# A change to a kernel

A Trainium2 kernel in Tile. Each change is traced through the code before it is run; then its result is given, and at the end why.

## The inputs

From the reference program:

~~~python
D_MODEL = 1024
BATCH = 1
SEQ = 512
DEPTH = 2
HEAD_DIM = 64
FOX_HEADS = 8
NSA_HEADS = 8
NSA_KV_HEADS = 2
NSA_GROUP = NSA_HEADS // NSA_KV_HEADS
CMP_BLOCK = 32
CMP_STRIDE = 16
CMP_HIDDEN = 4 * HEAD_DIM
SEL_BLOCK = 64
SEL_TOPK = 16
WINDOW = 512
Q_BLOCK = 128
ROPE_THETA = 500000.0
ROPE_DIM = HEAD_DIM // 4
D_FF = 4 * D_MODEL
RMS_EPS = 1e-6
FORGET_BIAS_INIT = 3.0
FORCE_SCORE = 1e6
NEG_BIG = -1e30
FOX_W = FOX_HEADS * HEAD_DIM
NSA_W = NSA_HEADS * HEAD_DIM
KV_W = NSA_KV_HEADS * HEAD_DIM
SPLITS = (FOX_W, FOX_W, FOX_W, FOX_HEADS, NSA_W, 6 * KV_W, 3 * NSA_HEADS, D_MODEL, D_MODEL)
D_IN = sum(SPLITS)
kernel_name = 'hybrid_fox_nsa_block'
_drawn_inputs = setup_inputs
def setup_inputs(seed: int = 0) -> dict:
    key = jax.random.key(seed)
    ks = jax.random.split(key, 17)
    f32 = jnp.float32
    nrm = lambda k, shape, fan_in: jax.random.normal(k, shape, f32) * fan_in ** -0.5
    return {
        'x': jax.random.normal(ks[0], (BATCH, SEQ, D_MODEL), f32),
        'norm_mix': 1.0 + 0.02 * jax.random.normal(ks[1], (DEPTH, D_MODEL), f32),
        'w_in': nrm(ks[2], (DEPTH, D_MODEL, D_IN), D_MODEL),
        'b_forget': FORGET_BIAS_INIT + 0.1 * jax.random.normal(ks[3], (DEPTH, FOX_HEADS), f32),
        'cmp_pos': 0.02 * jax.random.normal(ks[4], (DEPTH, 2, CMP_BLOCK, HEAD_DIM), f32),
        'cmp_w1': nrm(ks[5], (DEPTH, 2, CMP_BLOCK * HEAD_DIM, CMP_HIDDEN), CMP_BLOCK * HEAD_DIM),
        'cmp_b1': 0.02 * jax.random.normal(ks[6], (DEPTH, 2, CMP_HIDDEN), f32),
        'cmp_w2': nrm(ks[7], (DEPTH, 2, CMP_HIDDEN, HEAD_DIM), CMP_HIDDEN),
        'cmp_b2': 0.02 * jax.random.normal(ks[8], (DEPTH, 2, HEAD_DIM), f32),
        'w_o_fox': nrm(ks[9], (DEPTH, FOX_W, D_MODEL), FOX_W),
        'w_o_nsa': nrm(ks[10], (DEPTH, NSA_W, D_MODEL), NSA_W),
        'w_out': nrm(ks[11], (DEPTH, D_MODEL, D_MODEL), D_MODEL),
        'norm_mlp': 1.0 + 0.02 * jax.random.normal(ks[12], (DEPTH, D_MODEL), f32),
        'w_up': nrm(ks[13], (DEPTH, D_MODEL, D_FF), D_MODEL),
        'w_down': 0.5 * nrm(ks[14], (DEPTH, D_FF, D_MODEL), D_FF),
        'norm_final': 1.0 + 0.02 * jax.random.normal(ks[15], (D_MODEL,), f32),
    }
def setup_inputs(seed=0):
    import zlib
    import numpy as np
    out = dict(_drawn_inputs(seed))
    spreads = {}
    factors = {'norm_mix': 6.233,
     'b_forget': 3.511,
     'cmp_pos': 8.0,
     'cmp_b1': 8.0,
     'cmp_b2': 7.141,
     'norm_mlp': 3.565,
     'norm_final': 2.855}
    for name, (base, spread) in spreads.items():
        noise = np.random.default_rng([zlib.crc32(name.encode()), seed]).standard_normal(out[name].shape)
        drawn = base * np.exp(spread * noise) if base else spread * noise
        out[name] = __import__('jax').numpy.asarray(drawn.astype(out[name].dtype))
    for name, factor in factors.items():
        out[name] = (out[name] * factor).astype(out[name].dtype)
    return out
~~~

## The kernel

This version passes the check below. Parts that the changes do not touch are left out, as marked.

~~~python
from collections import deque
from contextlib import ExitStack
import numpy as np
import concourse.bacc as bacc
import concourse.bass as bass
import concourse.tile as tile
from concourse import mybir
from concourse.bass_utils import run_bass_kernel_spmd
F32 = mybir.dt.float32
F32R = mybir.dt.float32r
AF = mybir.ActivationFunctionType
OP = mybir.AluOpType
AX = mybir.AxisListType
L = 2
D = 1024
T = 512
KT = D // 128
NB = T // 128
# ... lines 19 to 44 left out
def constants():
# ... lines 46 to 55 left out
    t["cmask"] = np.where(ok, 0.0, NEG).astype(np.float32).reshape(128, 128)
    t["rowv"] = (q >= 31).astype(np.float32)
    cc, cs = rope_tables(np.arange(32) * 16 + 31)
    t["ccmp"] = np.concatenate([cc, cc], axis=1)
    t["scmp"] = np.concatenate([cs, cs], axis=1)
    return t
def col_blocks(w):
    k, m = w.shape
    return np.ascontiguousarray(w.reshape(k // 128, 128, m // 128, 128).transpose(2, 1, 0, 3))
def row_chunks(w):
    return np.ascontiguousarray(w.reshape(4, 2, 128, w.shape[1]).transpose(0, 2, 1, 3))
# ... lines 67 to 73 stand in the diff
        for p in range(4):
            order += [C_KA + 128 * p, C_QA + 128 * p]
        order += [C_KC, C_VC, C_KS, C_KW] + [C_QB + 128 * p for p in range(4)]
        order += [C_GA + 128 * m for m in range(8)] + [C_GB + 128 * m for m in range(8)]
        cols = np.concatenate([np.arange(c, c + 128) for c in order])
        wb.append(col_blocks(w[:, cols]))
        wva.append(row_chunks(w[:, C_VA:C_VA + 512]))
        g2 = np.concatenate([w[:, C_VS:C_VS + 128], w[:, C_VW:C_VW + 128],
                             w[:, C_F:C_F + 8], w[:, C_G:C_G + 24]], axis=1)
        wg2.append(row_chunks(g2))
        both = []
        for name in ("w_o_fox", "w_o_nsa"):
            b = col_blocks(a[name][l])
            both.append(b.reshape(4, 2, 128, 4 * 128).transpose(0, 2, 1, 3))
# ... lines 88 to 96 stand in the diff
        s["b2k"] = np.tile(a["cmp_b2"][l, 0], 2)[:, None]
        for n, i in (("pos_k", 0), ("pos_v", 1)):
            s[n] = a["cmp_pos"][l, i].reshape(16, 2, 64).transpose(1, 2, 0).reshape(128, 16)
        k2 = a["cmp_w2"][l, 0].reshape(2, 128, 64).transpose(1, 0, 2)
        s["w2k"] = np.concatenate([k2, k2], axis=2).reshape(128, 256)
        s["w2v"] = a["cmp_w2"][l, 1].reshape(2, 128, 64).transpose(1, 0, 2).reshape(128, 128)
        s["bf"] = np.broadcast_to(a["b_forget"][l], (128, 8))
        s["b2v"] = np.broadcast_to(a["cmp_b2"][l, 1], (128, 64))
# ... lines 105 to 112 stand in the diff
    d["gain"] = np.ascontiguousarray(np.stack(gains).reshape(5 * 8, 128).T, dtype=np.float32)
    cq, sq = rope_tables(np.arange(T))
    d["rope"] = np.ascontiguousarray(np.stack([cq, sq], axis=1))
    return d
def run(*gens):
    for g in gens:
        for _ in g:
            pass
class Body:
    def __init__(self, ctx, tc, nc, a):
        self.tc, self.nc, self.a = tc, nc, a
        P = lambda name, bufs, **kw: ctx.enter_context(tc.tile_pool(name=name, bufs=bufs, **kw))
        self.cp = P("cp", 1)
        self.sb = P("sb", 1)
# ... lines 127 to 139 stand in the diff
            self.nc.sync.dma_start(raw[:, :n], src)
            self.loaded.append((raw, src, n))
    def convert(self):
        nc = self.nc
        if not self.loaded:
            self.fetch()
        if not self.loaded:
            return
        raw, src, n = self.loaded.popleft()
        if self.spots:
            h, lo = self.spots.popleft()
        else:
            h = self.t("wh", [128, 1024], F32R)
            lo = self.t("wl", [128, 1024], F32R)
        nc.scalar.copy(h[:, :n], raw[:, :n])
        nc.vector.tensor_tensor(lo[:, :n], raw[:, :n], h[:, :n].bitcast(F32), op=OP.subtract)
        self.split.append((h, lo, src, n))
        self.fetch()
    def weights(self, src, n=1024):
        if not self.split:
            self.convert()
        h, lo, s, m = self.split.popleft()
        assert str(s) == str(src) and m == n, (s, src, n)
        return h, lo
    def ahead(self):
        if not self.split:
            self.convert()
    spots = ()
    raws = deque()
    def gemm(self, ps, w, k0, xs, ks=8, start=True, stop=True):
        h, lo = w
        mm = self.nc.tensor.matmul
        for i in range(ks):
            xh, xl = xs[i]
            c = slice((k0 + i) * 128, (k0 + i + 1) * 128)
            mm(ps, h[:, c], xh, start=start and i == 0, stop=False)
            mm(ps, h[:, c], xl, start=False, stop=False)
            mm(ps, lo[:, c], xh, start=False, stop=stop and i == ks - 1)
            if i == self.LEAD:
                self.ahead()
            if i % 2 == 1:
                yield
    LEAD = 1
    def block(self, src, xs, done, tag="mm"):
        w = self.weights(src)
        ps = self.p(tag)
        yield from self.gemm(ps, w, 0, xs)
        done(ps)
    def make_u(self, x, g, k):
        nc = self.nc
        h = self.t("uh", [128, T], F32R)
        lo = self.t("ul", [128, T], F32R)
        nc.scalar.activation(h, x, AF.Copy, scale=g[:, k:k + 1])
        nc.vector.scalar_tensor_tensor(lo, x, g[:, k:k + 1], h.bitcast(F32), op0=OP.mult, op1=OP.subtract)
        return h, lo
    def sumsq(self, x, acc, last=False):
        nc = self.nc
        n = x.shape[-1]
        s = self.t("tmp", [128, T], name="sq")[:, :n]
# ... lines 199 to 208 left out
        (nc.vector if last else nc.gpsimd).tensor_tensor(o, s, acc[0], op=OP.add)
# ... lines 210 to 212 left out
    def rstd(self, acc, tags=("O", "O"), wait=iter(()), exp=True, copy=True):
        nc = self.nc
        n = acc[0].shape[-1] // 128
        ps = self.p(tags[0])
# ... lines 217 to 230 left out
        for _ in range(2):
            next(wait, None)
        ps = self.p(tags[1])[:, :128 * n]
# ... lines 234 to 238 left out
        R = self.t("r", [128, T], name="R")[:, :128 * n]
        nc.scalar.copy(R, ps)
        return R, rc
    def token_proj(self, srcs, n, banks, u):
        mm = self.nc.tensor.matmul
        for c in range(4):
            first = len(srcs[c]) == 2
            parts = []
            for j in range(2):
                if len(u) <= 2 * c + j:
                    self.first_u(u, 2 * c + j)
                if first:
                    h, lo = self.weights(srcs[c][j], n)
                    parts.append((h[:, :n], lo[:, :n]))
            if not first:
                h, lo = self.weights(srcs[c][0], 2 * n)
# ... lines 255 to 257 left out
            for j in range(2):
                uh, ul = u[2 * c + j]
                h, lo = parts[j]
                first, last = c == 0 and j == 0, c == 3 and j == 1
# ... lines 262 to 269 left out
    def roped(self, ps):
        nc = self.nc
        sh = self.t("tmp", [128, T])
# ... lines 273 to 276 left out
        nc.vector.tensor_tensor(o, o, sh, op=OP.add)
# ... lines 278 to 282 left out
    def hilo(self, x, scale):
        nc = self.nc
        hl = self.t("hl", [128, 2, T], F32R)
# ... lines 286 to 288 left out
    def k_pair(self, x, fox=None):
        hl = self.hilo(x, 1.0)
# ... lines 291 to 299 left out
    def q_pair(self, x, fox=False):
        hl = self.hilo(x, 0.125)
# ... lines 302 to 347 left out
    def transposes(self, u):
# ... lines 349 to 351 left out
        for g in range(3):
            ps = self.p("PT")
            if g < 2:
                todo = [(i, g) for i in range(g, NB)]
            else:
                todo = [(3, 3), (2, 2), (3, 2)]
# ... lines 358 to 361 left out
            lo = self.t("t2", [128, T], F32R, name="ptl")
# ... lines 363 to 366 left out
    def values(self, u):
# ... lines 368 to 373 left out
        last = u.get("last", True)
        todo = [(0, 0, 0, 512), (1, 1, 0, 384), (2, 2, 128, 256), (3, 2, 0, 128)]
# ... lines 376 to 389 left out
    def out_pair(self, o):
        nc = self.nc
        h = self.t("oh", [128, T], F32R)
        lo = self.t("ol", [128, T], F32R)
# ... lines 394 to 420 left out
    def compress(self, kc, vc, small, l):
        nc, a = self.nc, self.a
        A = []
        for x, pos in ((kc, "pos_k"), (vc, "pos_v")):
            t = [self.t("t2", [128, 8, 2, 32], name="ca") for _ in range(2)]
            v = x.rearrange("p (n j r) -> p r j n", j=8, r=2)
            for half in range(2):
# ... lines 428 to 430 left out
                for h in range(2):
                    for r in range(2):
                        copy = nc.scalar.copy if half else nc.vector.tensor_copy
# ... lines 434 to 438 left out
        def load(c):
            for i in range(2 if c < 8 else 0):
                raw = self.t(("oh", "ol")[i], [128, T], name="w1")
                nc.sync.dma_start(raw, a["w1"][l, i, c].rearrange("p j m -> p (j m)"))
                loaded.append(raw)
# ... lines 444 to 473 left out
        nc.scalar.activation(x3, x3, AF.Tanh, scale=float(np.sqrt(2.0 / np.pi)))
        G = self.t("tmp", [128, 4, 64], name="G")
        nc.vector.scalar_tensor_tensor(G, x3, 1.0, g, op0=OP.add, op1=OP.mult)
        G = G.rearrange("p (c i) n -> p c i n", c=2)
# ... lines 478 to 483 left out
        ps = self.p("S")
# ... lines 485 to 494 left out
        sh = self.t("tmp", [128, 64])
# ... lines 496 to 511 left out
    def cmp_probs(self, hk, q2):
# ... lines 513 to 522 left out
        for b in range(NB):
            sl = slice(b * 128, (b + 1) * 128)
# ... lines 525 to 546 left out
        for b in range(NB):
            sl = slice(b * 128, (b + 1) * 128)
# ... lines 549 to 560 left out
    def setup(self):
# ... lines 562 to 569 left out
        self.kcz = self.cp.tile([128, 2, 2, 224], F32R, name="kcz")
        nc.gpsimd.memset(self.kcz.bitcast(F32), 0.0)
        self.vz = self.cp.tile([128, 2, 2, 128], F32R, name="vz")
        nc.gpsimd.memset(self.vz.bitcast(F32), 0.0)
    def forget(self, z):
        nc = self.nc
        f = [self.t("s32", [128, 32], name="f") for _ in range(5)]
        e, s, s2, p, m = f
        nc.vector.scalar_tensor_tensor(e, z, -1.0, z, op0=OP.mult, op1=OP.min)
        nc.scalar.activation(e, e, AF.Exp)
        nc.vector.tensor_scalar(s, e, 2.0, None, op0=OP.add)
        nc.vector.reciprocal(s, s)
        nc.vector.tensor_mul(s, s, e)
        nc.vector.tensor_mul(s2, s, s)
        nc.vector.tensor_scalar(p, s2, 1.0 / 15, None, op0=OP.mult)
        for c in (13, 11, 9, 7, 5, 3):
            nc.vector.scalar_tensor_tensor(p, p, 1.0 / c, s2, op0=OP.add, op1=OP.mult)
        nc.vector.scalar_tensor_tensor(p, p, 1.0, s, op0=OP.add, op1=OP.mult)
        nc.vector.tensor_scalar(m, z, 0.0, None, op0=OP.min)
        nc.vector.scalar_tensor_tensor(p, p, 2.0, m, op0=OP.mult, op1=OP.subtract)
        ps = self.p("S")
        for b in range(NB):
            lg = p[:, b * 8:(b + 1) * 8]
            s = slice(b * 128, (b + 1) * 128)
# ... lines 594 to 596 left out
        nc.scalar.copy(self.CC[0:8], ps[:8])
        nc.vector.tensor_sub(self.CC[32:40], ps[:8], self.CC[0:8].bitcast(F32))
    BUFS.update(th=1, s32=5, gates=1, z=1)
    def bank(self):
        return self.p(self.turn_tag())
    def turn_tag(self):
        self.turn += 1
        return ("mm", "S", "PT", "O")[self.turn % 4]
    turn = -1
    def order(self, l):
        a = self.a
        flat = lambda ap: ap.rearrange("p k c -> p (k c)")
        wb = [flat(a["wb"][l, i]) for i in range(32)]
        for c in range(4):
            s = a["wva"][l, c]
            if l == 0 and c == 0:
                yield from ((s[:, j], 512) for j in range(2))
            else:
                yield flat(s), 1024
        yield from ((flat(a["wg2"][l, c]), 576) for c in range(4))
        for i in (0, 1, 2, 3, 8, 9, 4, 5, 6, 7, 10, 12, 13, 11):
            yield wb[i], 1024
        wo = [[flat(a["wo"][l, f, m]) for m in range(4)] for f in range(2)]
        for m in range(8):
            yield wb[16 + m], 1024
            if m % 2 == 1:
                yield wo[0][m // 2], 1024
            if m in (1, 3):
                yield wb[14 + m // 2], 1024
        yield from ((wb[24 + m], 1024) for m in range(8))
# ... lines 627 to 634 stand in the diff
        va = [self.p(t) for t in ("S", "S", "PT", "PT")]
        src = [[a["wva"][l, c].rearrange("p j m -> p (j m)")] for c in range(4)]
        if l == 0:
            src[0] = [a["wva"][l, 0][:, j] for j in range(2)]
        g = self.token_proj(src, 512, va, u)
        for _ in range(6 if l else 8):
            next(g)
        self.R, self.rc = R, rc = self.rstd(self.acc, ("O", "O"), wait=g)
        run(g)
        small = self.small
        g2 = [self.p(t) for t in ("mm", "mm", "O", "O")]
        g = self.token_proj([[a["wg2"][l, c].rearrange("p j m -> p (j m)")] for c in range(4)], 288, g2, u)
        VF = []
        for b in range(NB):
            v = self.t("va", [128, 8, 128], F32R, name="vf")
            pv = va[b].rearrange("p (h d) -> p h d", h=8)
            nc.scalar.activation(v[:, :, :64], pv, AF.Copy, scale=rc[:, b:b + 1])
            nc.vector.scalar_tensor_tensor(v[:, :, 64:], pv, rc[:, b:b + 1], v[:, :, :64].bitcast(F32),
                                           op0=OP.mult, op1=OP.subtract)
            VF.append(v)
        run(g)
# ... lines 656 to 658 left out
        rch = self.t("s4", [128, NB], name="rch")
        nc.vector.tensor_scalar(rch, rc, 0.5, None, op0=OP.mult)
        for b in range(NB):
            pv = g2[b][:, :256].rearrange("p (h d) -> p h d", h=4)
            r = rc[:, b:b + 1]
            nc.vector.scalar_tensor_tensor(z[:, b], g2[b][:, 256:264], r, small[:, OFF["bf"]:OFF["bf"] + 8],
                                           op0=OP.mult, op1=OP.add)
            nc.scalar.activation(th[:, b], g2[b][:, 264:288], AF.Tanh, scale=rch[:, b:b + 1])
            nc.scalar.activation(VN[:, b, :, :64], pv, AF.Copy, scale=r)
            nc.vector.scalar_tensor_tensor(VN[:, b, :, 64:], pv, r, VN[:, b, :, :64].bitcast(F32),
                                           op0=OP.mult, op1=OP.subtract)
        self.gates = gt = self.t("gates", [128, NB, 3, 8])
        nc.vector.tensor_scalar(gt, th.rearrange("p b (h c) -> p b c h", c=3), 0.5, 0.5, op0=OP.mult, op1=OP.add)
        for b in range(NB):
            nc.vector.tensor_scalar(gt[:, b, 0], gt[:, b, 0], self.const("rowv")[:, b:b + 1], None, op0=OP.mult)
        self.CRS = self.t("crs", [128, 2, T])
        nc.sync.dma_start(self.CRS, a["rope"])
        for i in range(2):
            nc.gpsimd.tensor_tensor(self.CRS[:, i], self.CRS[:, i], R, op=OP.mult)
        self.forget(z.rearrange("p b h -> p (b h)"))
        st = {}
        def proj(i, key, fn, tag="mm"):
            def done(ps):
                st[key] = fn(ps)
            return self.block(wb[i], u, done, tag)
        def fox_unit(h):
            p, e = divmod(h, 2)
            un = dict(q=lambda: st["qa", p][0][:, e], qx=lambda: st["qa", p][1][e], k=lambda: st["ka", p][:, e], O=[None],
                      ready=lambda: ("qa", p) in st and ("ka", p) in st,
                      v=lambda b: VF[b][:, h])
            def after():
                if e == 0:
                    st["oa", p] = self.t("tmp2", [128, T], name="o")
                self.out_half(un["O"][0], st["oa", p], e)
# ... lines 693 to 735 left out
        def half(kind, m, w):
            xs = ya if kind == 0 else yb
# ... lines 738 to 740 left out
        def gate_tanh(ps, tag="tmp"):
            s = self.t(tag, [128, T], name="gate")
            nc.vector.tensor_mul(s, ps, R)
            nc.scalar.activation(s, s, AF.Tanh, scale=0.5)
            return s
        def gated(m0):
            for m in (m0, m0 + 1):
                yield from proj(16 + m, ("ga", m), gate_tanh)
            w = self.weights(a["wo"][l, 0, m0 // 2].rearrange("p i c -> p (i c)"))
            for m in (m0, m0 + 1):
                yield from half(0, m, w)
                nc.vector.scalar_tensor_tensor(MA[m // 2][:, m % 2], st["ga", m], 1.0, st["y"],
                                               op0=OP.add, op1=OP.mult)
        def fill2():
            yield from beside(cmp_gen(0), gated(0))
            yield from qproj(2)
            yield from gated(2)
            yield from qproj(3)
            yield from beside(cmp_gen(1), gated(4))
            yield from gated(6)
            for m in range(8):
                yield from proj(24 + m, ("gb", m), lambda ps: gate_tanh(ps, ("oh", "ol")[m % 2]))
# ... lines 763 to 767 left out
        yb = [st["ob", p] for p in range(4)]
        mixed = []
        def mix():
            y = MA[len(mixed) // 2][:, len(mixed) % 2]
            h = self.t("oh", [128, T], F32R)
            lo = self.t("ol", [128, T], F32R)
            nc.scalar.activation(h, y, AF.Copy, scale=0.5)
            nc.vector.scalar_tensor_tensor(lo, y, 0.5, h.bitcast(F32), op0=OP.mult, op1=OP.subtract)
            mixed.append((h, lo))
        for m in range(8):
            if m % 2 == 0:
                w = self.weights(a["wo"][l, 1, m // 2].rearrange("p i c -> p (i c)"))
            run(half(1, m, w))
            t, y = st["gb", m], MA[m // 2][:, m % 2]
            nc.vector.scalar_tensor_tensor(t, t, 1.0, st["y"], op0=OP.add, op1=OP.mult)
# ... lines 783 to 787 left out
        x = [self.t("t2", [128, T], name="x") for _ in range(KT)]
# ... lines 789 to 791 left out
        gm = self.gain[:, 16 * l + 8:16 * l + 16]
        u = []
        for m in range(8):
            ps = self.bank()
            w = self.weights(a["wout"][l, m].rearrange("p k c -> p (k c)"))
            run(self.gemm(ps, w, 0, mixed))
            nc.vector.tensor_add(x[m], x[m], ps)
            u.append(self.make_u(x[m], gm, m))
            acc = self.sumsq(x[m], acc, m == 7)
        return self.mlp(l, x, u, acc, gm)
# ... lines 802 to 881 stand in the diff
        nc, a = self.nc, self.a
        n = T // 2
        spots = []
        for _ in range(2):
            t = self.t("kd", [128, 2, 1024], F32R, name="wkd")
            spots.append((t[:, 0], t[:, 1]))
        for tag in ("va", "va", "q2"):
            spots.append(tuple(self.t(tag, [128, 1024], F32R, name="w" + tag) for _ in range(2)))
        t = self.t("vn", [128, 2, 1024], F32R, name="wvn")
        spots.append((t[:, 0], t[:, 1]))
        spots = deque(spots)
        self.spots = spots
        ws = []
        xs = [[(h[:, s], lo[:, s]) for h, lo in acts] for s in (slice(0, n), slice(n, T))]
        def weigh():
            ws.append(self.weights(wdn[len(ws)].rearrange("p k c -> p (k c)")))
        def products(f, m):
            if f == 0 and m:
                weigh()
            ps = self.bank()[:, :n]
            if f == 0 and m == 0:
                weigh()
                yield from self.gemm(ps, ws[0], 0, xs[f][:7], ks=7, stop=False)
                p1 = self.bank()[:, :n]
                weigh()
                yield from self.gemm(p1, ws[1], 0, xs[f][:7], ks=7, stop=False)
                yield from self.gemm(ps, ws[0], 7, xs[f][7:], ks=1, start=False)
                add(f, 0, ps)
                yield from self.gemm(p1, ws[1], 7, xs[f][7:], ks=1, start=False)
                add(f, 1, p1)
            else:
                yield from self.gemm(ps, ws[m], 0, xs[f])
                add(f, m, ps)
        def add(f, m, ps):
# ... lines 916 to 918 left out
            nc.scalar.activation(xm, xm, AF.Copy, scale=self.gain[:, 32 + m:33 + m])
        def out(f, wait):
            R, _ = self.rstd(acc[f], (self.turn_tag(), self.turn_tag()), wait=wait, exp=False, copy=f == 0)
            for k, w in ((0, 1), (1, 1), (2, 2), (4, 2), (6, 2)):
                y = self.t("t2", [128, 2, n], name="y")[:, :w]
                for j in range(w):
                    eng = nc.gpsimd if f == 0 and k + j in (0, 3, 5, 7) else nc.vector
                    eng.tensor_tensor(y[:, j], x[k + j][:, f * n:(f + 1) * n], R, op=OP.mult)
                nc.sync.dma_start(a["yT"][f, :, k:k + w], y)
        acc = [[], []]
        run(chain(*[products(0, m) for m in (0, 2, 3, 4, 5, 6, 7)]))
        rest = chain(*[products(1, m) for m in range(8)])
        for _ in range(6):
            next(rest)
        out(0, rest)
        run(rest)
        out(1, iter(()))
    FOX_FILL = 1.8
    NSA_FILL = 0.95
    BUFS.update(tmp2=1)
    WARM = 10
    def load_small(self, l):
        if l < L:
            self.small = self.t("small", [128, N_SMALL])
            self.nc.sync.dma_start(self.small, self.a["small"][l])
    def first_u(self, u, k):
        x = self.t("t2", [128, T], name="x")
        self.nc.sync.dma_start(x, self.a["xT"][k])
        u.append(self.make_u(x, self.gain[:, :8], k))
        self.acc = self.sumsq(x, self.acc, k == KT - 1)
    def go(self):
# ... lines 950 to 954 left out
        ones = self.t("tmp", [128, 128], name="ones")
        nc.vector.memset(ones, 1.0)
        ps = self.p("PT")
        for _ in range(self.WARM):
            nc.tensor.matmul(ps[:, :128], ones, ones, start=True, stop=True)
        warm = self.t("s4", [128, 1], name="warm")
        nc.scalar.activation(warm, ones[:, :1], AF.Exp)
        self.xs = [self.dp.tile([128, T], F32, name=f"xs{k}") for k in range(KT)]
        self.x_src = [a["xT"][k] for k in range(KT)]
        self.acc, u = [], []
        self.plan = deque(x for l in range(L) for x in self.order(l))
        self.loaded, self.split = deque(), deque()
        self.raws = deque(("e", "e"))
# ... lines 968 to 977 stand in the diff
        t34h = b.t("vn", [128, 2, 4, 256], F32R, name="t34")
        one = lambda tag: b.t(tag, [128, 4, 256], F32R, name="b_" + tag)
# ... lines 980 to 987 stand in the diff
            for i in (p, p + 4):
                t = b.t("t2", [128, T], name="bs")
                V.scalar_tensor_tensor(t, self.x[i], self.gm[:, i:i + 1], R, op0=OP.mult, op1=OP.mult)
                q.append(t)
                yield
            (b11, b12), (b21, b22) = ((t[:, :256], t[:, 256:]) for t in q)
            t12, t34 = (b.t("t2", [128, 2, 256], name="ts") for _ in range(2))
            V.tensor_tensor(t12[:, 0], b12, b11, op=OP.subtract)
            V.tensor_tensor(t12[:, 1], b22, t12[:, 0], op=OP.subtract)
            yield
            V.tensor_tensor(t34[:, 0], b12, b22, op=OP.subtract)
            V.tensor_tensor(t34[:, 1], b21, t12[:, 1], op=OP.subtract)
            yield
            A = nc.scalar
            A.copy(t12h[:, :, p], t12)
            A.copy(t34h[:, :, p], t34)
            A.copy(h11[:, p], b11)
            A.copy(h21[:, p], b21)
            A.activation(h22[:, p], b22, AF.Copy, scale=-1.0)
            f = lambda ap: ap.bitcast(F32)
            V.tensor_tensor(t12l[:, :, p], t12, f(t12h[:, :, p]), op=OP.subtract)
            yield
            V.tensor_tensor(t3l[:, p], t34[:, 0], f(t34h[:, 0, p]), op=OP.subtract)
            V.tensor_tensor(t4l[:, p], t34[:, 1], f(t34h[:, 1, p]), op=OP.subtract)
            yield
            V.tensor_tensor(l11[:, p], b11, f(h11[:, p]), op=OP.subtract)
            V.tensor_tensor(l21[:, p], b21, f(h21[:, p]), op=OP.subtract)
# ... lines 1015 to 1120 stand in the diff
def beside(a, b):
    for _ in b:
        next(a, None)
        yield
    yield from a
def alternate(a, b):
    live = [a, b]
    while live:
        for g in list(live):
            try:
                next(g)
            except StopIteration:
                live.remove(g)
# ... lines 1134 to 1140 stand in the diff
    with tile.TileContext(nc) as tc, ExitStack() as ctx:
        Body(ctx, tc, nc, a).go()
    return nc
def kernel(**inputs):
    arrays = layout({k: np.asarray(v) for k, v in inputs.items()})
    nc = build(arrays)
    r = run_bass_kernel_spmd(nc, [arrays], core_ids=[0])
    y = np.asarray(r.results[0]["yT"])
    return np.ascontiguousarray(y.transpose(0, 3, 2, 1)).reshape(1, T, D)
~~~

## The check

Each version is built for the chip and then run in the instruction-level simulator with its race detector on. The run must end, and the outputs must be finite and agree with the reference within bounds. A version can fail by a data race, a semaphore race, a deadlock, NaN or inf, wrong values, a read of memory that it has not written, or a refusal by the build. The simulator fills memory that was never written with NaN and refuses most reads of bytes that still belong to an earlier tile. Tile gives a tile its slot at its first write; tiles of one tag take their slots in the order in which the code first writes them, while other ready work may be reordered; a deadlock over slots is found when the kernel is built.

## Change 1, to the kernel above

~~~diff
--- before.py
+++ after.py
@@ -67,7 +67,7 @@
 def layout(a):
     d = {}
     d["xT"] = np.ascontiguousarray(a["x"].reshape(T, D).T.reshape(KT, 128, T))
-    wb, wva, wg2, wo, wout, wup, wdn, wd2, w1, small = ([] for _ in range(10))
+    wb, wva, wg2, wo, wout, wup, wdn, wds, w1, small = ([] for _ in range(10))
     for l in range(L):
         w = a["w_in"][l]
         order = []
@@ -88,9 +88,16 @@
         wo.append(np.stack(both))
         wout.append(col_blocks(a["w_out"][l]))
         wup.append(col_blocks(a["w_up"][l]))
-        wdn.append(col_blocks(a["w_down"][l][3072:]))
-        b = a["w_down"][l][:3072].reshape(6, 4, 128, 4, 2, 128)
-        wd2.append(b.transpose(0, 3, 2, 4, 1, 5).reshape(6, 4, 128, 1024))
+        wd = a["w_down"][l]
+        wdn.append(col_blocks(wd[:1024]))
+        kp = lambda r, p: (wd[r:r + 256 * p].reshape(p, 2, 128, 8, 128).transpose(3, 2, 1, 0, 4)
+                           .reshape(8, 128, 256 * p))
+        wds.append([kp(1024 * c, 4) for c in (1, 2)])
+        if l + 1 < L:
+            wd3 = kp(3072, 3)
+            wdt = (wd[3840:].reshape(2, 128, 2, 4, 128).transpose(2, 1, 3, 0, 4).reshape(2, 128, 1024))
+        else:
+            wde = col_blocks(wd[3072:])
         w1.append(a["cmp_w1"][l].reshape(2, 8, 2, 128, 256).transpose(0, 1, 3, 2, 4))
         s = {}
         s["b1"] = a["cmp_b1"][l].reshape(2, 2, 128).transpose(2, 1, 0).reshape(128, 4)
@@ -105,8 +112,9 @@
         small.append(np.concatenate([s[n] for n in COLS], axis=1))
     st = lambda v: np.ascontiguousarray(np.stack(v), dtype=np.float32)
     d["wb"], d["wva"], d["wg2"], d["wo"] = st(wb), st(wva), st(wg2), st(wo)
-    d["wout"], d["wup"], d["wdn"], d["wd2"], d["w1"], d["small"] = (
-        st(v) for v in (wout, wup, wdn, wd2, w1, small))
+    d["wout"], d["wup"], d["wdn"], d["wds"], d["w1"], d["small"] = (
+        st(v) for v in (wout, wup, wdn, wds, w1, small))
+    d["wd3"], d["wdt"], d["wde"] = st(wd3), st(wdt), st(wde)
     c = constants()
     d["const"] = np.ascontiguousarray(np.concatenate([c[n] for n in CONST], axis=1), dtype=np.float32)
     gains = [a["norm_mix"][0], a["norm_mlp"][0], a["norm_mix"][1], a["norm_mlp"][1], a["norm_final"]]
@@ -127,13 +135,13 @@
         self.ps = P("ps", 2, space=bass.MemoryType.PSUM)
         self.dp = P("dp", 1, space=bass.MemoryType.DRAM)
     BUFS = dict(raw=2, wh=2, wl=2, uh=8, ul=8, oh=8, ol=8, va=4, kd=2, q2=3, vn=1, e=2, t2=12, tmp=3,
-                hl=1, r=1, crs=1, small=1, cc=1, s4=6, big=1, kcz=1, g4=2)
+                hl=1, r=1, crs=2, small=1, cc=1, s4=6, big=1, kcz=1, g4=2)
     def t(self, tag, shape, dt=F32, name=None):
         return self.sb.tile(shape, dt, name=name or tag, tag=tag, bufs=self.BUFS[tag])
     def p(self, tag):
         return self.ps.tile([128, 512], F32, name="ps_" + tag, tag=tag, bufs=2)
     def fetch(self):
-        if self.plan:
+        if self.plan and self.plan[0] is not None:
             src, n, *tag = self.plan.popleft()
             tag = tag[0] if tag else self.raws.popleft() if self.raws else "raw"
             raw = self.t(tag, [128, 1024], name="raw")
@@ -627,8 +635,12 @@
         yield from ((wo[1][m], 1024) for m in range(4))
         yield from ((flat(a["wout"][l, m]), 1024) for m in range(8))
         yield from ((flat(a["wup"][l, j]), 1024) for j in range(self.PLAIN))
-        yield from ((a["wd2"][l, c, m], 1024, *(("crs",) if 4 * c + m > 5 else ())) for c in range(6) for m in range(4))
-        yield from ((flat(a["wdn"][l, m]), 1024, *(("crs",) if m == 0 else ())) for m in range(8))
+        yield from ((flat(a["wdn"][l, m]), 1024) for m in range(8))
+        yield None
+        if l + 1 < L:
+            yield from ((a["wdt"][m], 1024, "e") for m in range(2))
+        else:
+            yield from ((flat(a["wde"][m]), 1024, *(("e",) if m < 2 else ())) for m in range(8))
     def layer(self, l, u):
         nc, a = self.nc, self.a
         wb = a["wb"][l].rearrange("m p k c -> m p (k c)")
@@ -802,80 +814,116 @@
     PLAIN = 8
     def mlp(self, l, x, u, acc, gm):
         nc, a = self.nc, self.a
+        S = Pairs(self, l, x, gm)
+        c4 = lambda: self.t("crs", [128, 2, T], name="c")
+        def plain(c, out):
+            for i in range(2):
+                h = self.t("oh", [128, T], F32R)
+                lo = self.t("ol", [128, T], F32R)
+                nc.scalar.copy(h, c[:, i])
+                nc.vector.tensor_tensor(lo, c[:, i], h.bitcast(F32), op=OP.subtract)
+                out.append((h, lo))
+                yield
         R = None
         pend = []
         acts = []
-        def act(ps):
-            t = self.t("tmp", [128, T])
-            nc.vector.scalar_tensor_tensor(t, ps, 0.0, R, op0=OP.max, op1=OP.mult)
-            h = self.t("oh", [128, T], F32R)
-            lo = self.t("ol", [128, T], F32R)
-            nc.scalar.activation(t, t, AF.Square)
-            nc.scalar.copy(h, t)
-            nc.vector.tensor_tensor(lo, t, h.bitcast(F32), op=OP.subtract)
-            acts.append((h, lo))
-        def down(c, m, w):
-            ps = self.bank()
-            yield from self.gemm(ps, w, 4 * (m % 2), acts[4 * c:4 * c + 4], ks=4)
-            nc.vector.tensor_add(x[m], x[m], ps)
-        def downs():
-            for c in range(6):
-                for m in range(8):
-                    if m % 2 == 0:
-                        w = self.weights(a["wd2"][l, c, m // 2])
-                    yield lambda: run(down(c, m, w))
-        S = Strassen(self, l, x, gm)
-        D = downs()
-        raws = [None] * 16
-        g0 = self.PLAIN // 2
-        S.load(g0)
+        def act(ps, half):
+            c = half[0][:, half[1]]
+            nc.vector.scalar_tensor_tensor(c, ps, 0.0, R, op0=OP.max, op1=OP.mult)
+            nc.scalar.activation(c, c, AF.Square)
+            if half[1]:
+                run(plain(half[0], acts))
+        halves = []
+        S.load(0)
         for j in range(self.PLAIN):
             ps = self.bank()
             w = self.weights(a["wup"][l, j].rearrange("p k c -> p (k c)"))
             run(self.gemm(ps, w, 0, u))
-            if R is None and j == 0:
-                pend.append(ps)
+            if j % 2 == 0:
+                c = c4()
+            pend.append((ps, (c, j % 2)))
+            if j == 0:
                 continue
             if R is None:
                 R, _ = self.rstd(acc, (self.turn_tag(), self.turn_tag()))
                 prep = S.prepare(R)
-                for p in pend:
-                    act(p)
-            act(ps)
-            for _ in range(3):
-                next(prep, None)
-        conv = S.convert(g0)
-        for i in range(12):
-            next(D)()
-            if i < 7:
-                next(prep, None)
-                next(prep, None)
-            elif i == 7:
-                run(prep)
-            else:
+            for p in pend:
+                act(*p)
+            pend = []
+            next(prep, None)
+            next(prep, None)
+        def downs():
+            for m in range(8):
+                ps = self.bank()
+                w = self.weights(a["wdn"][l, m].rearrange("p k c -> p (k c)"))
+                yield from self.gemm(ps, w, 0, acts)
+                nc.vector.tensor_add(x[m], x[m], ps)
+                yield
+        D = downs()
+        chunks = [S.chunk(c, 4) for c in (1, 2)]
+        if l + 1 < L:
+            chunks.append(S.chunk(3, 3))
+        conv = S.convert(0)
+        for i in range(40):
+            next(D)
+            if i % 5 in (0, 4):
+                for _ in range(4):
+                    next(prep, None)
+            if i == 32:
+                S.load(1)
+            if i % 5 == 2 and i > 10:
                 next(conv, None)
                 next(conv, None)
-            if i == 10:
-                S.load(g0 + 1)
+        run(prep)
         run(conv)
-        for g, n in zip(range(g0, 16), (2, 2, 3, 3, 4, 4, 4, 4, 4, 4, 2, 0)):
-            S.load(g + 2)
-            S.unit(g, D, n, acts)
+        todo = S.todo
+        up = lambda g: S.up(g, c4)
+        last = []
+        c = up(4)
+        todo.append(S.combos(c, chunks[0], 0))
+        for p, g in enumerate((5, 6, 7)):
+            c = up(g)
+            todo.append(S.combos(c, chunks[0], p + 1))
+        c = up(8)
+        S.down(chunks[0])
+        todo.append(S.combos(c, chunks[1], 0))
+        for p, g in enumerate((9, 10, 11)):
+            c = up(g)
+            todo.append(S.combos(c, chunks[1], p + 1))
+        c = up(12)
+        S.down(chunks[1])
+        self.plan.popleft()
+        self.fetch()
+        if l + 1 < L:
+            todo.append(S.combos(c, chunks[2], 0))
+            for p, g in enumerate((13, 14)):
+                c = up(g)
+                todo.append(S.combos(c, chunks[2], p + 1))
+            c = up(15)
+            todo.append(plain(c, last))
+            self.ahead()
+            S.down(chunks[2])
+        else:
+            todo.append(plain(c, last))
+            for g in (13, 14, 15):
+                c = up(g)
+                todo.append(plain(c, last))
+        S.flush()
         u_next = []
-        acts = acts[24:]
         if l + 1 < L:
             acc = []
             self.load_small(l + 1)
             for m in range(8):
                 ps = self.bank()
-                w = self.weights(a["wdn"][l, m].rearrange("p k c -> p (k c)"))
-                run(self.gemm(ps, w, 0, acts))
+                if m % 4 == 0:
+                    w = self.weights(a["wdt"][m // 4])
+                run(self.gemm(ps, w, 2 * (m % 4), last, ks=2))
                 nc.vector.tensor_add(x[m], x[m], ps)
                 acc = self.sumsq(x[m], acc, m == 7)
                 u_next.append(self.make_u(x[m], self.gain[:, 16 * l + 16:16 * l + 24], m))
                 nc.scalar.dma_start(self.xs[m], x[m])
         else:
-            self.last(x, acts, a["wdn"][l])
+            self.last(x, last, a["wde"])
         self.acc = acc
         return u_next
     def last(self, x, acts, wdn):
@@ -968,10 +1016,26 @@
         for l in range(L):
             u = self.layer(l, u)
             self.x_src = self.xs
-class Strassen:
+class Pairs:
     def __init__(self, body, l, x, gm):
         self.b, self.nc, self.l, self.x, self.gm = body, body.nc, l, x, gm
-        self.raw, self.ops = {}, {}
+        self.raw, self.ops, self.src = {}, {}, []
+        self.done = 0
+        self.todo = deque()
+        wup, wds = body.a["wup"][l], body.a["wds"][l]
+        flat = lambda m: wup[m].rearrange("p k c -> p (k c)")
+        up = lambda g: self.src.append((flat(2 * g + 1), flat(2 * g), 4))
+        up(4)
+        for c, gs in ((0, (5, 6, 7, 8)), (1, (9, 10, 11, 12))):
+            for g in gs:
+                up(g)
+            for i in range(4):
+                self.src.append((wds[c, 2 * i + 1], wds[c, 2 * i], 4))
+        for g in (13, 14, 15):
+            up(g)
+        if l + 1 < L:
+            for i in range(4):
+                self.src.append((body.a["wd3"][2 * i + 1], body.a["wd3"][2 * i], 3))
     def prepare(self, R):
         b, nc = self.b, self.nc
         t12h, t12l = (b.t("kd", [128, 2, 4, 256], F32R, name="t12") for _ in range(2))
@@ -980,8 +1044,9 @@
         t3l, t4l, h11, l11 = (one("va") for _ in range(4))
         h21, l21, h22 = (one("q2") for _ in range(3))
         l22 = one("hl")
-        self.xs = [(h11, l11), (t12h[:, 0], t12l[:, 0]), (t12h[:, 1], t12l[:, 1]), (t34h[:, 1], t4l),
-                   (t34h[:, 0], t3l), (h21, l21), (h22, l22)]
+        xs = [(h11, l11), (t12h[:, 0], t12l[:, 0]), (t12h[:, 1], t12l[:, 1]), (t34h[:, 1], t4l),
+              (t34h[:, 0], t3l), (h21, l21), (h22, l22)]
+        self.xs = [[(h[:, p], lo[:, p]) for p in range(4)] for h, lo in xs]
         V = nc.vector
         for p in range(4):
             q = []
@@ -1015,106 +1080,156 @@
             yield
             V.scalar_tensor_tensor(l22[:, p], b22, -1.0, f(h22[:, p]), op0=OP.mult, op1=OP.subtract)
             yield
-    def load(self, g):
-        if g < 16:
+    def chunk(self, c, n):
+        return [[None] * n for _ in range(7)]
+    def combos(self, c, xs, p):
+        b, nc = self.b, self.nc
+        V, A = nc.vector, nc.scalar
+        f = lambda ap: ap.bitcast(F32)
+        pair = lambda tag, dt=F32R: b.t(tag, [128, 2, 256], dt, name="k_" + tag)
+        t13, t24 = (pair("tmp", F32) for _ in range(2))
+        b11, b12, b21, b22 = (c[:, i, s] for i in range(2) for s in (slice(0, 256), slice(256, T)))
+        V.tensor_tensor(t13[:, 0], b12, b11, op=OP.subtract)
+        V.tensor_tensor(t13[:, 1], b12, b22, op=OP.subtract)
+        V.tensor_tensor(t24[:, 0], b22, t13[:, 0], op=OP.subtract)
+        V.tensor_tensor(t24[:, 1], b21, t24[:, 0], op=OP.subtract)
+        h13, h24 = pair("oh"), pair("oh")
+        A.copy(h13, t13)
+        A.copy(h24, t24)
+        yield
+        l13, l24 = pair("ol"), pair("ol")
+        V.tensor_tensor(l13, t13, f(h13), op=OP.subtract)
+        V.tensor_tensor(l24, t24, f(h24), op=OP.subtract)
+        yield
+        q = b.t(("wh", "wl")[p % 2], [128, 4, 256], F32R, name="k_q")
+        z = pair("t2")
+        A.copy(q[:, :2], c[:, :, :256])
+        A.activation(z[:, 0], b22, AF.Copy, scale=-1.0)
+        yield
+        V.tensor_tensor(q[:, 2:], c[:, :, :256], f(q[:, :2]), op=OP.subtract)
+        V.scalar_tensor_tensor(z[:, 1], b22, -1.0, f(z[:, 0]), op0=OP.mult, op1=OP.subtract)
+        for i, hl in enumerate(((q[:, 0], q[:, 2]), (h13[:, 0], l13[:, 0]), (h24[:, 0], l24[:, 0]),
+                                (h24[:, 1], l24[:, 1]), (h13[:, 1], l13[:, 1]), (q[:, 1], q[:, 3]),
+                                (z[:, 0], z[:, 1]))):
+            xs[i][p] = hl
+        yield
+    def flush(self):
+        while self.todo:
+            run(self.todo.popleft())
+    def load(self, k):
+        if k < len(self.src):
             b = self.b
-            self.raw[g] = []
-            for m in (2 * g + 1, 2 * g):
-                t = b.t(("e", "raw")[g % 2], [128, 1024], name="raw")
-                self.nc.sync.dma_start(t, b.a["wup"][self.l, m].rearrange("p k c -> p (k c)"))
-                self.raw[g].append(t)
-    def convert(self, g):
-        if g == 16:
+            *rows, p = self.src[k]
+            self.raw[k] = []
+            for r in rows:
+                t = b.t(("e", "raw")[k % 2], [128, 1024], name="raw")[:, :256 * p]
+                self.nc.sync.dma_start(t, r)
+                self.raw[k].append(t)
+    ORDER = (3, 0, 1, 2, 5, 4, 6)
+    def convert(self, k):
+        if k >= len(self.src):
             return
         b, nc = self.b, self.nc
-        r1, r2 = self.raw.pop(g)
-        a11, a12, a21, a22 = r1[:, :512], r1[:, 512:], r2[:, :512], r2[:, 512:]
-        s1, s2, s3, s4 = (b.t("t2", [128, 512], name="s") for _ in range(4))
-        G = nc.gpsimd
-        G.tensor_tensor(s1, a21, a22, op=OP.add)
-        G.tensor_tensor(s3, a11, a21, op=OP.add)
-        ops = self.ops[g] = []
-        for i, src in enumerate((a11, s1, s2, a12, s3, a22, s4)):
+        r1, r2 = self.raw.pop(k)
+        n = 128 * self.src[k][2]
+        a11, a12, a21, a22 = r1[:, :n], r1[:, n:], r2[:, :n], r2[:, n:]
+        ops = self.ops[k] = {}
+        V, G = nc.vector, nc.gpsimd
+        for i in self.ORDER:
             if i == 2:
-                nc.vector.tensor_tensor(s2, s1, a11, op=OP.add)
-                nc.vector.tensor_tensor(s4, s2, a12, op=OP.add)
-            h = b.t("uh", [128, 512], F32R, name="sh")
-            lo = b.t("ul", [128, 512], F32R, name="sl")
+                V.tensor_tensor(a22, a22, a11, op=OP.add)
+            elif i == 6:
+                V.tensor_tensor(a22, a22, a12, op=OP.add)
+            src = {0: a11, 4: a21, 5: a12}.get(i, a22)
+            h = b.t("uh", [128, 512], F32R, name="sh")[:, :n]
+            lo = b.t("ul", [128, 512], F32R, name="sl")[:, :n]
             nc.scalar.copy(h, src)
-            nc.vector.tensor_tensor(lo, src, h.bitcast(F32), op=OP.subtract)
-            ops.append((h, lo))
-            yield
-    def product(self, ps, g, i, new):
-        h, lo = self.ops[g][(0, 1, 2, 5, 4, 3, 6)[i]]
-        xh, xl = self.xs[i]
+            V.tensor_tensor(lo, src, h.bitcast(F32), op=OP.subtract)
+            ops[i] = (h, lo)
+            if i == 3:
+                G.dma_start(a22, a21, accum_op=OP.add)
+                G.dma_start(a21, a11, accum_op=OP.add)
+            yield
+    def product(self, ps, k, i, xs, new):
+        h, lo = self.ops[k][i]
+        n = len(xs[i])
         def mm(w, x, **kw):
             self.nc.tensor.matmul(ps, w, x, skip_group_check=True, **kw)
-        for p in range(4):
+        for p in range(n):
             c = slice(p * 128, (p + 1) * 128)
-            mm(h[:, c], xh[:, p], start=new and p == 0, stop=False)
-            mm(h[:, c], xl[:, p], start=False, stop=False)
-            mm(lo[:, c], xh[:, p], start=False, stop=p == 3)
-    def unit(self, g, D, n, acts):
+            xh, xl = xs[i][p]
+            mm(h[:, c], xh, start=new and p == 0, stop=False)
+            mm(h[:, c], xl, start=False, stop=False)
+            mm(lo[:, c], xh, start=False, stop=p == n - 1)
+    def unit(self, xs, out):
         b, nc = self.b, self.nc
-        V, A, G = nc.vector, nc.scalar, nc.gpsimd
-        conv = self.convert(g + 1)
-        todo = iter(range(n))
-        def between():
-            if next(todo, None) is not None:
-                next(D)()
-        def product(i, onto=None):
-            ps = b.bank()[:, :256] if onto is None else onto
-            self.product(ps, g, i, onto is None)
-            return ps
+        A = nc.scalar
+        k = self.done
+        self.done += 1
+        self.load(k + 2)
+        conv = self.convert(k + 1)
         bank = lambda: b.bank()[:, :256]
-        p1 = product(0)
-        c1 = b.t("tmp", [128, T], name="c1")
-        c2 = b.t("tmp", [128, T], name="c2")
-        yz = b.t("tmp2", [128, 2, 256], name="y")
+        def product(ps, i, new=False):
+            self.product(ps, k, i, xs, new)
+        def side():
+            next(conv, None)
+            while self.todo and next(self.todo[0], StopIteration) is StopIteration:
+                self.todo.popleft()
+        yz = b.t("tmp2", [128, 2, 256], name="yz")
         y, z = yz[:, 0], yz[:, 1]
-        q = bank()
-        A.activation(q, p1, AF.Copy, scale=-1.0)
-        next(conv, None)
-        p5 = product(1)
-        next(conv, None)
-        between()
-        product(2, q)
+        a, q, n = bank(), bank(), bank()
+        product(a, 0, True)
+        A.activation(q, a, AF.Copy, scale=-1.0)
+        side()
+        product(n, 1, True)
+        A.copy(z, n)
+        side()
+        product(q, 2)
         A.activation(y, q, AF.Copy, scale=-1.0)
-        next(conv, None)
-        product(5, p1)
-        A.activation(c1[:, :256], p1, AF.Relu)
-        next(conv, None)
-        between()
-        product(4, q)
+        side()
+        product(a, 5)
+        out(0, a)
+        side()
+        product(q, 4)
         r = bank()
         A.copy(r, q)
-        A.copy(z, p5)
-        V.tensor_tensor(c2[:, 256:], z, q, op=OP.add)
-        next(conv, None)
-        between()
-        product(3, r)
-        A.activation(c2[:, :256], r, AF.Relu)
-        pair = [None, None]
-        self.act(c2, pair, 0)
-        next(conv, None)
-        product(6, p5)
-        V.tensor_tensor(c1[:, 256:], y, p5, op=OP.subtract)
-        self.act(c1, pair, 1)
-        acts += pair
-        next(conv, None)
-        between()
+        out(1, q, z)
+        side()
+        product(n, 6)
+        out(2, n, y)
+        side()
+        product(r, 3)
+        out(3, r)
+        side()
         for _ in conv:
             pass
-    def act(self, c, pair, i):
-        b, nc = self.b, self.nc
-        h = b.t("oh", [128, T], F32R)
-        lo = b.t("ol", [128, T], F32R)
-        d = c[:, 256:]
-        nc.scalar.activation(d, d, AF.Relu)
-        nc.scalar.activation(c, c, AF.Square)
-        nc.scalar.copy(h, c)
-        nc.gpsimd.tensor_tensor(lo, c, h.bitcast(F32), op=OP.subtract)
-        pair[i] = (h, lo)
+    def up(self, g, c4):
+        V, A = self.nc.vector, self.nc.scalar
+        c = c4()
+        def out(i, ps, s=None):
+            if i == 0:
+                A.activation(c[:, 1, :256], ps, AF.Relu)
+            elif i == 1:
+                V.tensor_tensor(c[:, 0, 256:], s, ps, op=OP.add)
+            elif i == 2:
+                V.tensor_tensor(c[:, 1, 256:], s, ps, op=OP.subtract)
+                A.activation(c[:, :, 256:], c[:, :, 256:], AF.Relu)
+            else:
+                A.activation(c[:, 0, :256], ps, AF.Relu)
+                A.activation(c, c, AF.Square)
+        self.unit(self.xs, out)
+        return c
+    def down(self, xs):
+        self.flush()
+        V = self.nc.vector
+        for m in range(4):
+            x2, x1 = self.x[2 * m], self.x[2 * m + 1]
+            def out(i, ps, s=None):
+                xa = (x1[:, :256], x2[:, 256:], x1[:, 256:], x2[:, :256])[i]
+                if s is not None:
+                    V.tensor_tensor(xa, xa, s, op=OP.add)
+                V.tensor_tensor(xa, xa, ps, op=OP.subtract if i == 2 else OP.add)
+            self.unit(xs, out)
 def chain(*gens):
     for g in gens:
         yield from g
@@ -1134,7 +1249,7 @@
             else:
                 yield
 def build(arrays):
-    nc = bacc.Bacc("TRN2", target_bir_lowering=False, num_devices=1)
+    nc = bacc.Bacc("TRN2", target_bir_lowering=False, num_devices=1, dynamic_dma_scratch_size=8192)
     a = {k: nc.dram_tensor(k, v.shape, mybir.dt.from_np(v.dtype), kind="ExternalInput").ap()
          for k, v in arrays.items()}
     a["yT"] = nc.dram_tensor("yT", (2, 128, KT, T // 2), F32, kind="ExternalOutput").ap()
~~~

### Trace

1. Hunks in order.
 - `layout`: `wd2` becomes `wds`, plus `wd3`, `wdt` (layer 0) and `wde` (layer 1); `wdn` now holds rows 0..1023 of `w_down`.
 - `BUFS`: `crs` goes from 1 to 2. `fetch` stops at a `None` in the plan.
 - `order`: `wdn`, then `None`, then two `wdt` (tag "e") for layer 0, or eight `wde` (the first two on "e") for layer 1.
 - `mlp`: rewritten around `Pairs`, with tags `crs`, `oh`, `ol`, `tmp`, `wh`, `wl`, `t2`.
 - `Pairs`: a source list, `combos`, an in-place `convert` with accumulating DMAs, and a new `unit`, `up` and `down`.
 - `build`: `dynamic_dma_scratch_size=8192`.

2. Layout. For `kp(3072, 3)`, 768 rows reshape to (3,2,128,8,128), giving (8,128,768). `wdt` takes 256 rows to (2,128,2,4,128), then (2,128,1024). The layer-0 tail calls `gemm(ps, w, 2 * (m % 4), last, ks=2)`: block k0+i matches the (4,2,128) column order. `wd3` and `wdt` are set for l=0 and `wde` for l=1, so every name exists before `st`.

3. Is the in-place sum in `convert` right? The order is (3,0,1,2,5,4,6). At i=3, a22 is split first; then `G.dma_start(a22, a21, accum_op=OP.add)` makes s1 and `G.dma_start(a21, a11, accum_op=OP.add)` makes s3. At i=2, a22+=a11 gives s2; at i=6, a22+=a12 gives s4. The old formulas are s1=a21+a22, s3=a11+a21, s2=s1+a11, s4=s2+a12. The product map also agrees: 3 is a22, 5 is a12, 4 is s3. The Trainium skill's DMA page says that accumulation is for SWDGE, so the GpSimd queue is the legal one. It also says that two DMAs are not ordered by their queue; here the second writes a21, which the first reads, and Tile tracks that dependency and puts a semaphore on it. This closes.

4. Operand slots `uh`/`ul`, 8 each. Unit k holds 7; `convert(k+1)` takes one per `side()`, after products 0,1,2,5,4,6,3. The first step takes slot 8; each later step follows at least one finished product. The tile for i=3 is allocated first and used last, but slots come from a free pool, so no rotation is forced. This closes.

5. The plain downs. Each `wdn` product gives 5 yields (4 in `gemm`, 1 after the add), so 40 steps cover m=0..7. At i=30, `ahead` converts `wdn[7]`, and the next `fetch` meets `None`. At i=32 `S.load(1)` takes both `raw` slots, whose readers have been emitted. At i=35 `convert` finds nothing and returns. This closes.

6. Counts for layer 0 after that. `src`: index 0 is up(4); 1-4 up(5..8); 5-8 `wds[0]`; 9-12 up(9..12); 13-16 `wds[1]`; 17-19 up(13..15); 20-23 `wd3`. The calls in `mlp` run in the same order, so `self.done` meets the right source.
 `combos` slots: 2 `oh` per pair, 8 for four pairs; the third chunk takes 6, plus 2 for `plain`, which is 8. `t2`: 8 x tiles plus 4 z tiles is 12. These fit.

7. Tag "e", `bufs` 2 in the printed `BUFS`. `load(k)` takes two tiles of `("e", "raw")[k % 2]`. Unit 16, the last of `S.down(chunks[1])`, issues `load(18)`: two "e". Then `self.plan.popleft()` and `self.fetch()` issue `wdt[0]` with tag "e". Unit 17 issues `load(19)` on "raw" and `convert(18)`, which lets both load-18 tiles go. `wdt[0]` then takes one "e" slot. Unit 18 (up(14)) issues `load(20)`: two "e". The first takes the other slot; the second needs the slot of `wdt[0]`, since tiles of one tag are first written in code order.

8. When does `wdt[0]` let its slot go? Its readers are in `convert`: `nc.scalar.copy(h[:, :n], raw[:, :n])` and the subtract into `lo`. They are emitted by `self.ahead()` after up(15), with `h = self.t("wh", ...)`, because `spots` is `()` for layer 0. Could Tile run that copy early, since it is independent of unit 19? That depends on a free `wh` slot.

9. Tag `wh`, 2 slots. In `combos`, `q = b.t(("wh", "wl")[p % 2], ...)`. Chunk 2 has p=0,1,2: `wh`, `wl`, `wh`. The generator for p=2 is queued after up(14) and stepped in the sides of up(15): five steps, seven sides, so it is all emitted before `self.ahead()`. In code order the `wh` tiles are p=0, p=2, then `h` of `wdt[0]`. Chunk 1's two are released by unit 16. So `h` waits until p=0 or p=2 is released. Both hold xs[0] and xs[5], which every unit 20..23 of `S.down(chunks[2])` reads; neither is free before unit 23.

10. Closing the circle:
 - units 20..23 need `ops[20]` first;
 - `convert(20)` begins with i=3, which reads a22 in `r2`, the second tile of `load(20)`;
 - that tile needs the "e" slot of `wdt[0]`;
 - that slot needs the copy into `h`;
 - `h` needs a `wh` slot held until unit 23.
 No reordering opens this, because both slot orders are fixed by code order.

11. Can an "e" slot come from elsewhere? `self.raws` supplied "e" only at the start, and `t` passes `bufs=self.BUFS[tag]`. The printed updates touch `th`, `s32`, `gates`, `z` and `tmp2`, not `e` or `wh`; some lines are left out. For layer 1 `src` ends at 19, so no load after 18 uses "e" and the circle does not arise. Layer 0 does reach `load(20)`.

12. Other places. PSUM: a unit holds a, q, n and r on four different tags of two slots each, which is safe. `crs`: each c that an `up` returns is read by `combos` or `plain`, during the next `up` or in a flush, so two slots serve. Space: `crs` adds 4096 bytes per partition, and the DMA scratch is given as 8192; the full total cannot be formed here. The products' output routing agrees with the old c1/c2 halves.

13. Weighing. The values and operands examined hold. The cycle between the "e" slot of `wdt[0]` and the `wh` slots of the third chunk in layer 0 is met on every schedule and should be found when the kernel is built. A refusal for space or for the accumulating DMA is a smaller possibility. The forecast is a deadlock over slots.

Verdict before the run: it deadlocks (chance of passing: 6 in 100).

### Result

The version deadlocked.

~~~text
DeadlockException: Deadlock detected!
Tile raw_7683 (needed by I-7684, InstDMACopy from kernel.py::1126) is waiting for a slot of tag 'e' of pool 'sb' (bufs=2); all of that tag's slots are held by raw_7522, raw_7681.
Tile wh_7992 (needed by I-7994, InstTensorCopy from kernel.py::162) is waiting for a slot of tag 'wh' (without tag= or offset=, a tile's tag is its name) of pool 'sb' (bufs=2); all of that tag's slots are held by k_q_7600, k_q_7912.
Tile raw_8120 (needed by I-8121, InstDMACopy from kernel.py::1126) is waiting for a slot of tag 'raw' (without tag= or offset=, a tile's tag is its name) of pool 'sb' (bufs=2); all of that tag's slots are held by raw_7837, raw_7839.
Tile qx_9006 (needed by I-9007, InstMemset from kernel.py::320) is waiting for a slot of tag 'oh' of pool 'sb' (bufs=8); all of that tag's slots are held by k_oh_7558, k_oh_7559, k_oh_7714, k_oh_7715, k_oh_7870, k_oh_7871, oh_7998, oh_8002.
Tile qx_9010 (needed by I-9011, InstMemset from kernel.py::320) is waiting for a slot of tag 'ol' of pool 'sb' (bufs=8); all of that tag's slots are held by k_ol_7579, k_ol_7580, k_ol_7735, k_ol_7736, k_ol_7891, k_ol_7892, ol_7999, ol_8003.
If the tiles on a line above must be live at the same time, raise bufs= for their tag or give some of them another tag.
  line 1261, in kernel: nc = build(arrays)
  line 1256, in build: with tile.TileContext(nc) as tc, ExitStack() as ctx:
~~~

## Trying a fix

Step 10 found this circle: raw_7683, second tile of `load(20)`, waits behind raw_7522 (`wdt[0]`), whose copy needs wh_7992 behind k_q_7600 and k_q_7912. `load(22)` also uses "e", so layer 0's fetch and `ahead` must follow `S.down(chunks[2])`.

~~~diff
--- before.py
+++ after.py
@@ -893,6 +893,4 @@
         c = up(12)
         S.down(chunks[1])
-        self.plan.popleft()
-        self.fetch()
         if l + 1 < L:
             todo.append(S.combos(c, chunks[2], 0))
@@ -902,7 +900,11 @@
             c = up(15)
             todo.append(plain(c, last))
+            S.down(chunks[2])
+            self.plan.popleft()
+            self.fetch()
             self.ahead()
-            S.down(chunks[2])
         else:
+            self.plan.popleft()
+            self.fetch()
             todo.append(plain(c, last))
             for g in (13, 14, 15):
~~~

The "e" tiles of `load(20)` and `load(22)` now precede `wdt[0]` and are freed by units 19 and 21. Its `wh` copy waits only for unit 23, which no longer depends on it. Layer 1 keeps its order, and no later load there uses "e". No slots or bytes are added. A race around the accumulating DMAs or a wrong value could still have been hidden by the first refusal, but a pass is more likely. Chance of passing: 80 in 100.

The patched version passed the check.

The pass confirms the moved order for the check; it was not run on a chip. The patch cures the fault: it puts the load of `wdt[0]` behind all loads of the third chunk. It gives up no earlier conversion, since both `wh` slots stay held until unit 23 in either order. "must follow `S.down(chunks[2])`" is too strong: following `load(22)`, issued in unit 20, breaks this circle. "no later load there uses "e"" is false: `wde[1]` does. "waits only for unit 23" omits the copy's own load.

## Why change 1 failed

The deciding rule comes from the stated check: tiles of one tag are first written in the order of the code, so `load(20)` cannot take its slots ahead of `wdt[0]`, which keeps one of the two. Before the change, the weights planned during `mlp` used `raw` or `crs`, so during `mlp` the tag `e` served only the loads of `Strassen`, and no operand of `Strassen.product` sat in `wh`. The change put `wdt` on `e` beside the loads of `Pairs`, with `wdt[0]` ahead of `load(20)`, and put the `q` operands of `combos` on `wh`, where the copy of `wdt[0]` also needs a slot.

On a chip. The build stops while the instructions are being ordered, so no program exists and nothing reaches a chip.

The trace in hindsight. Steps 7 to 10 decided it, and they hold: the held `e` slot, then both `wh` slots, then the circle. Recounted: units 17 to 19 are `up(13)` to `up(15)`, units 20 to 23 the last `down`; `combos` takes five steps against seven sides; the third chunk and `plain` hold 8 `oh` tiles, as the message lists. The doubt in step 11 about left-out lines is settled, since the message gives `bufs=2` for both tags. The doubts of step 13 about space and the accumulating DMA are settled for the check by the patched version, which keeps both and passes.

To carry over. When a prefetch is placed ahead of other loads on the same tag, find the instruction that frees its slot and every slot that instruction itself needs. If all slots of one such tag are held by tiles whose release waits for a later load, and that load can only get the slot of the prefetch, the build deadlocks.
